# A change to a kernel

A Trainium2 kernel in raw Bass. Each change is traced through the code before it is run; then its result is given, and at the end why.

## The inputs

From the reference program:

~~~python
D_MODEL = 1024
BATCH = 1
SEQ = 256
DEPTH = 2
N_MIXERS = 3
N_HEADS = 8
HEAD_DIM = D_MODEL // N_HEADS
ROT_DIM = HEAD_DIM // 4
ROPE_THETA = 500000.0
MOBA_BLOCK = 256
MOBA_TOPK = 3
Q_CHUNK = 16
POOL_WINDOWS = (2, 4, 8, 16)
N_POOL_GROUPS = len(POOL_WINDOWS)
POOL_GROUP_DIM = D_MODEL // N_POOL_GROUPS
CONV_WIDTH = 3
D_FF = 4 * D_MODEL
NORM_EPS = 1e-6
NEG_INF = -1e30
DEPTH_2 = 1
N_MEM = 256
SSD_EXPAND = 2
D_INNER = SSD_EXPAND * D_MODEL
SSD_HEAD_DIM = 64
SSD_HEADS = D_INNER // SSD_HEAD_DIM
SSD_GROUPS = 4
SSD_STATE = 128
CONV_WIDTH_2 = 4
SSD_CHUNK = 128
XBC_DIM = D_INNER + 2 * SSD_GROUPS * SSD_STATE
MLA_HEADS = 16
QK_NOPE_DIM = 64
QK_ROPE_DIM = 32
QK_HEAD_DIM = QK_NOPE_DIM + QK_ROPE_DIM
V_HEAD_DIM = 64
Q_LORA_RANK = 384
KV_LORA_RANK = 256
ROPE_THETA_2 = 10000.0
Q_BLOCK = 128
XA_HEADS = 4
XA_HEAD_DIM = D_MODEL // XA_HEADS
N_EXPERT_GROUPS = 4
EXPERTS_PER_GROUP = 8
N_EXPERTS = N_EXPERT_GROUPS * EXPERTS_PER_GROUP
TOP_K = 2
D_EXPERT = 256
def setup_inputs(seed=0):
    out = dict(first_inputs(seed))
    for name, value in second_inputs(seed + 1).items():
        if name != "x":
            out[name + "_2"] = value
    return out
def setup_inputs(seed=0):
    import zlib
    import numpy as np
    out = dict(_drawn_inputs(seed))
    spreads = {}
    factors = {'conv_b_2': 2.972,
     'ssd_norm_2': 3.568,
     'q_a_norm_2': 5.51,
     'kv_a_norm_2': 8.0,
     'norm_xattn_2': 8.0,
     'norm_mem_2': 8.0,
     'norm_moe_2': 3.189,
     'b_router_group_2': 6.037,
     'b_router_expert_2': 7.08,
     'norm_final_2': 2.809}
    for name, (base, spread) in spreads.items():
        noise = np.random.default_rng([zlib.crc32(name.encode()), seed]).standard_normal(out[name].shape)
        drawn = base * np.exp(spread * noise) if base else spread * noise
        out[name] = jnp.asarray(drawn.astype(out[name].dtype))
    for name, factor in factors.items():
        out[name] = (out[name] * factor).astype(out[name].dtype)
    return out
~~~

## The kernel

This version passes the check below. Parts that the changes do not touch are left out, as marked.

~~~python
import math
from contextlib import ExitStack
import numpy as np
import concourse.bass as bass
from concourse import mybir
F32 = mybir.dt.float32
F32R = mybir.dt.float32r
BF16 = mybir.dt.bfloat16
I32 = mybir.dt.int32
ALU = mybir.AluOpType
ACT = mybir.ActivationFunctionType
AX_X = mybir.AxisListType.X
P = 128
TOK = 256
TB = TOK // P
D = 1024
KT = D // P
EPS = 1e-6
NEG = -1e30
H1 = 8
ROT = 32
DFF = 4096
FC = DFF // TOK
# ... lines 24 to 31 left out
MH, QK, NOPE, VH = 16, 96, 64, 64
# ... lines 33 to 37 left out
O_Z, O_XBC, O_DT = 0, DIN, DIN + XBC
# ... lines 39 to 41 left out
O_GS = O_KR + ROT
# ... lines 43 to 71 left out
A_MERGE, A_QH, A_KH, A_VH = 2048, 4096, 8192, 18432
A_XQ, A_XK, A_XV, A_MEM, A_MIN = 0, 2048, 4096, 8192, 10240
# ... lines 74 to 78 left out
M_UNITS, M_RAW, M_COLS, M_END = 0, 4096, 12288, 20480
# ... lines 80 to 121 left out
class Counts:
    def __init__(self):
        self.loads, self.fills, self.split, self.ordinal = {}, {}, [], {}
# ... lines 125 to 127 left out
    def load(self, key, freed_by=None, kind=None):
# ... lines 129 to 140 left out
    def done(self, key, halves=2):
        return 2 * self.ordinal[key] + halves
    def fill_each(self, stage, n, banks, units=None):
        for j in range(n):
            self.fill(banks[j % len(banks)], stage, j, units=units(j) if units else None)
# ... lines 146 to 155 left out
    def mlp(self, i):
        self.fill(2, "norm", 2 * i + 1)
        stage = f"mlp{i}"
# ... lines 159 to 165 left out
def plan():
# ... lines 167 to 197 left out
        for stage, first in (("z", 16), ("gates", 24)):
# ... lines 199 to 214 left out
    for j in range(4):
        c.fill(j % 2, "qh", j, units=c.done(("qb", j)))
        c.fill(4 + j % 2, "qr", j, units=c.done(("qb", j), 1))
    for j in range(2):
# ... lines 219 to 225 stand in the diff
    c.attention(LATENT)
    for j in range(4):
        c.load(("mout", j), kind="cols")
    c.fill_each("mout", 4, (0, 1, 6, 7), lambda j: c.done(("mout", j)))
    for j in range(4):
        c.load(("wo2", j), kind="cols")
    c.fill_each("wo2", 4, (4, 5), lambda j: c.done(("wo2", j)))
    c.fill_each("memT", 4, (0, 1, 2, 3))
    c.fill(0, "norm", 8)
    c.fill(0, "norm", 14)
    for stage, j in CROSSED_CHUNKS:
        c.load((stage, j), kind="k" if stage == "xkv" and j >= 4 else "cols")
# ... lines 238 to 256 left out
def build_two_blocks(nc, a, out):
    c = plan()
    W, FILL, SPLIT = c.loads, c.fills, c.split
    with ExitStack() as ctx:
# ... lines 261 to 284 left out
        rope_a = sb("rope_a", [P, 2, TOK])
# ... lines 286 to 299 left out
        with nc.sbuf_tensor("arena", [P, ARENA], F32) as arena:
# ... lines 301 to 303 left out
        with nc.sbuf_tensor("expert_cols", [P, M_END - M_COLS], F32R) as moe_cols:
# ... lines 305 to 311 left out
        xh = x_parts[:, 0:KT * TOK].rearrange("p (k t) -> p k t", k=KT)
        xl = x_parts[:, KT * TOK:].rearrange("p (k t) -> p k t", k=KT)
# ... lines 314 to 331 left out
        merged = at(A_MERGE, KT, TOK)
# ... lines 333 to 353 left out
        qh = at(A_QH, MH, TOK)
        kh = at(A_KH, MH, TOK)
        vh = at(A_VH, TB, D)
# ... lines 357 to 360 left out
        mem_in = at(A_MIN, TB, D)
        UNIT_ORDER = units_in_order()
# ... lines 363 to 392 left out
        before = cb_sb[:, 0:P]
        before_bits, ones_bits = (cb_sb[:, P + 64 * i:P + 64 * (i + 1)].bitcast(BF16) for i in range(2))
        mask_bits = kpe[:, 192:224].bitcast(BF16).rearrange("p (b e) -> p b e", b=TB)
        full = [sem(f"full{b}") for b in range(8)]
        made = [sem(f"made{b}") for b in range(8)]
        w_in = [sem(f"w_in{s}") for s in range(SLOTS)]
        s = {n: sem(n) for n in (
            "const_in", "rows_in", "x_in", "mem_in", "band_in", "pos_in", "par_in", "router_in", "zeros_set",
            "gain_in", "final_in", "back_in0", "back_in1", "unit_high", "unit_low", "unit_used", "scaled_x", "x_squared", "half_mean", "root_done",
            "rstd_ready", "masks_ready", "cleared", "nat_high", "nat_low", "sort_ready", "sorted_full", "sorted_high",
# ... lines 403 to 409 stand in the diff
            "folded", "fold_step", "acum_high", "acum_low", "row_ready",
            "conv_first", "col_ready", "y_scaled", "dve_both", "xt_ready", "xh_ready", "out_stored", "rt_sub",
            "rt_exp", "dt_u", "dt_e", "angle", "sines")}
        pair_in = [sem(f"pair_in{i}") for i in range(3)]
# ... lines 414 to 422 left out
        NORM = {
# ... lines 424 to 430 left out
            6: (qa, 3, "q_a_norm_2", 0, qa, None),
            7: (ckv, 2, "kv_a_norm_2", 0, ckv, None),
            14: (x, KT, "norm_xattn_2", 0, None, "wo2"),
        }
# ... lines 435 to 441 stand in the diff
        PIECES = {n: [(0, NORM[n][1])] if n in (6, 7) else [(k, k + 2) for k in range(0, NORM[n][1], 2)]
                  for n in NORM_ORDER if n != "merged"}
        SQ_NO, XN_NO, total, pieces = {}, {}, 0, 0
        for n in NORM_ORDER:
            XN_NO[n], SQ_NO[n] = total, pieces
            total += KT if n == "merged" else NORM[n][1]
            pieces += len(PIECES.get(n, ()))
        FOLDED = [1, 3, 8, 14]
        def norms_before(n):
            return [m for m in SPLIT_NORMS if m != "merged"].index(n)
# ... lines 452 to 474 left out
        def half_views(n, half):
            key, kind = SPLIT[n]
            slot = W[key][0]
            stage, j = key
# ... lines 479 to 493 left out
        def half_pieces(n, half):
            stage = SPLIT[n][0][0]
            _, src, high, low = half_views(n, half)
# ... lines 497 to 509 left out
        def _(sp):
            def rows_of(w, n):
                return w.rearrange("(k p) n -> p k n", p=P)[:, :, n]
            def wait_free(freed):
# ... lines 514 to 517 left out
                else:
                    b, _, n, _ = FILL[freed]
                    sp.wait_ge(full[b], n)
# ... lines 521 to 547 left out
            sp.dma_start(router_w[:, :, 0:EG], rows_of(a["w_router_group_2"][0], slice(0, EG))).then_inc(s["router_in"], 16)
            sp.dma_start(router_w[:, :, EG:], rows_of(a["w_router_expert_2"][0], slice(0, NE))).then_inc(s["router_in"], 16)
# ... lines 550 to 553 left out
            def mlp_loads(i):
                up = a["mlp_w_up"][i].rearrange("(k p) (c n) -> c p k n", p=P, n=TOK)
                down = a["mlp_w_down"][i].rearrange("(c k p) n -> c p k n", p=P, k=2)
                stage = f"mlp{i}"
                def up_down(it, n, parts=(0, 1), first=False):
                    for half in parts:
                        n0 = (2 * n - 1 + half) if n else 0
                        slot, _, freed = W[stage, n0]
                        if first:
                            wait_free(freed)
                        else:
                            sp.wait_ge(s["lo_ready"], it * 16 + 2 * (c.ordinal[stage, n0] - 3))
# ... lines 566 to 575 left out
                slot, _, freed = W[stage, 2 * FC - 1]
# ... lines 577 to 583 left out
            for j, (c0, n) in enumerate(((O_DT, SH + P), (O_QA + P, 2 * P), (O_KV, KLR), (O_KR, ROT))):
                load("win", j, rows_of(wi, slice(c0, c0 + n)), n)
            for j in WIN_ORDER[4:]:
                stage, first = ((O_XBC, 4), (O_Z, 16), (O_GS, 24))[j // 8 - 1 if j >= 16 else 0]
                at_column = stage + (j - first) * TOK
                load("win", j, rows_of(wi, slice(at_column, at_column + TOK)), TOK)
            for j in range(4):
                load("qb", j, rows_of(a["w_q_b_2"][0], slice(j * 4 * QK, (j + 1) * 4 * QK)), 4 * QK)
            for j in range(2):
                load("kvb", j, rows_of(a["w_kv_b_2"][0], slice(j * D, (j + 1) * D)), D)
            so = a["w_ssd_out_2"][0].rearrange("(c k p) n -> c p k n", p=P, k=2)
            for j in range(8):
                load("sout", j, so[j], D)
# ... lines 597 to 606 stand in the diff
            sp.dma_start(gain_pk[:], a["norm_moe_2"].rearrange("o (p k) -> p (o k)", p=P)).then_inc(s["gain_in"], 16)
            sp.dma_start(iota_row, a["consts"][:, C_N:]).then_inc(s["gain_in"], 16)
            wg, wu, wd = (a[name][0].rearrange("e (p k) n -> e p (k n)", p=P)
                          for name in ("w_exp_gate_2", "w_exp_up_2", "w_exp_down_2"))
            def which(n):
                if n < NE:
                    return slice(n, n + 1)
# ... lines 614 to 625 left out
            sp.wait_ge(s["units_done"], c.done(("xkv", 7)))
# ... lines 627 to 649 left out
        def _(pe):
            def open_bank(*key):
                b, n, _, _ = FILL[key]
                if n > 1:
                    pe.wait_ge(made[b], n - 1)
                return b
            def wait_made(*key):
                b, n, _, _ = FILL[key]
                pe.wait_ge(made[b], n)
            def weights(stage, j, k, n):
                slot, no, _ = W[stage, j]
                pe.wait_ge(w_in[slot], 16 * no)
                return ring[:, slot, 0:k * n].rearrange("p (k n) -> p k n", k=k)
            def norm_sum(n, squares=sq):
                tiles = NORM[n][1]
                b = open_bank("norm", n)
                for piece, (k0, k1) in enumerate(PIECES[n]):
                    pe.wait_ge(s["sq_ready"], SQ_NO[n] + piece + 1)
                    for k in range(k0, k1):
                        mm = pe.matmul(bank(b)[:, 0:TOK], ones, squares[:, k, :], start=(k == 0), stop=(k == tiles - 1))
                mm.then_inc(full[b], 1)
            def folded_sum(n, squares):
                b = open_bank("norm", n)
                pe.wait_ge(s["folded"], FOLDED.index(n) + 1)
                pe.matmul(bank(b)[:, 0:TOK], ones, squares[:, 0, :], start=True, stop=True).then_inc(full[b], 1)
            def column_of_row(*key):
# ... lines 676 to 680 left out
                mm.then_inc(full[b], 1)
# ... lines 682 to 688 left out
            def project(stage, j, key, src, parts=BOTH, n=TOK):
                b = open_bank(*key)
                w = weights(stage, j, KT, n)
                product(b, w, src, KT, parts).then_inc(full[b], 1)
# ... lines 693 to 696 left out
            def split_half(n, half, shift=0):
                _, _, high, low = half_views(n, half)
                pe.wait_ge(s["lo_ready"], shift + (2 * n + half + 1))
                return high, low
            def project_split(n, b, xn_from=None, shift=0, parts=(xh, xl), head_of=None):
                for m in range(2):
                    high, low = split_half(n, m, shift)
                    width = high.shape[2]
                    for k in range(KT):
                        if xn_from is not None and m == 0:
                            pe.wait_ge(s["xn_ready"], xn_from + k + 1)
                        if head_of is not None and m == 0:
                            wait_made("O", head_of(k))
                        mm = three(bank2(b)[0:width, m, :], high[:, k, :], low[:, k, :], parts[0][:, k, :],
                                   parts[1][:, k, :], k == 0, k == KT - 1)
                    mm.then_inc(s["units_done"], 1)
            def project_split_natural(n, b, parts=(xh, xl)):
                for half in range(2):
# ... lines 715 to 721 left out
                    mm.then_inc(s["units_done"], 1)
            def attention(at, scores, values, key_blocks, meanwhile=None):
                for i in range(at.heads + at.o_lag):
                    if i < at.heads:
                        b = open_bank("S", at.first + i)
                        scores(i, b).then_inc(full[b], 1)
                    n = i - at.t_lag
                    if 0 <= n < at.heads:
                        b = open_bank("T", at.first + n)
                        pe.wait_ge(s["p_ready"], P_NO[at] + (n + 1) * (1 if at.shared else 2))
# ... lines 732 to 735 left out
                        mm.then_inc(full[b], 1)
# ... lines 737 to 739 left out
                    if n >= 0:
# ... lines 741 to 744 left out
                        if n % at.pair == at.pair - 1:
                            mm.then_inc(full[b], 1)
            CAUSAL = ((0, 0), (P, P), (2 * P, 2 * P))
            CROSS = ((0, 0), (P, 2 * P), (2 * P, P), (3 * P, 3 * P))
            def mlp(i):
                stage = f"mlp{i}"
# ... lines 751 to 757 left out
                def down(it, n, last=False):
                    pe.wait_ge(s["hid_ready"], it * 4 + (FC * i + n + 1))
# ... lines 760 to 839 left out
            for half in range(2):
# ... lines 841 to 851 left out
                if half == 0:
# ... lines 853 to 858 left out
                    mm.then_inc(full[b], 1)
            pe.wait_ge(s["band_in"], 16)
            for g in range(4):
# ... lines 862 to 868 left out
                mm.then_inc(full[b], 1)
            mlp(1)
            banks = [open_bank("norm", n) for n in (4, 5)]
            for piece in range(KT // 2):
                for i, squares in enumerate((sq, sq_late)):
                    pe.wait_ge(s["sq_ready"], SQ_NO[5] + 2 * piece + i + 1)
                    for k in (2 * piece, 2 * piece + 1):
                        mm = pe.matmul(bank(banks[i])[:, 0:TOK], ones, squares[:, k, :], start=(k == 0), stop=(k == KT - 1))
                    if piece == KT // 2 - 1:
                        mm.then_inc(full[banks[i]], 1)
# ... lines 879 to 890 left out
            mm.then_inc(full[b], 1)
# ... lines 892 to 895 left out
            for g in range(NG):
                def decays(q):
# ... lines 898 to 902 left out
                    mm.then_inc(full[b], 1)
                def products():
# ... lines 905 to 912 left out
                    mm.then_inc(full[b], 1)
                    b = open_bank("bn", g)
                    pe.transpose(bank(b)[:, 0:P], xbc[:, ZT + g, 0:P], ident).then_inc(full[b], 1)
                def turn_inputs():
                    for ch in range(TB):
# ... lines 918 to 920 left out
                        mm.then_inc(full[b], 1)
                    decays(2)
                    decays(3)
                def state():
# ... lines 925 to 927 left out
                    pe.matmul(bank(b), bn_nat, xw, start=True, stop=True).then_inc(full[b], 1)
# ... lines 929 to 949 left out
                for half in range(2):
# ... lines 951 to 959 left out
                    mm.then_inc(full[b], 1)
            def ssd_out(i):
                if i < 16:
# ... lines 963 to 976 left out
                    mm.then_inc(s["units_done"], 1)
            pe.wait_ge(s["latent_low"], 1)
            for j in range(4):
                n = c.ordinal["qb", j]
                b, br = open_bank("qh", j), open_bank("qr", j)
                def no_rope(half):
                    _, high, low = half_pieces(n, half)[0]
# ... lines 984 to 993 left out
                mm.then_inc(s["units_done"], 1)
                no_rope(1).then_inc(s["units_done"], 1)
# ... lines 996 to 998 left out
            for part in range(4):
# ... lines 1000 to 1002 left out
                for tb in range(TB):
                    t = slice(tb * P, (tb + 1) * P)
                    key = ("vh", part // 2 * 2 + tb)
                    b = FILL[key][0] if part % 2 else open_bank(*key)
                    for k in range(2):
                        mm = three(bank2(b)[:, part % 2, :], xh[:, 3 + k, t], xl[:, 3 + k, t], high[:, k, 1], low[:, k, 1],
                                   k == 0, k == 1)
                    if part % 2:
                        mm.then_inc(full[b], 1)
                b = open_bank("kh", part)
                for m in range(2):
                    for k in range(2):
                        mc = slice(m * P, (m + 1) * P)
# ... lines 1016 to 1033 stand in the diff
                if j == 2:
                    pe.wait_ge(s["mem_in"], 16)
                    for i in range(4):
                        b = open_bank("memT", i)
                        for m in range(2):
                            for tb in range(TB):
                                mm = pe.transpose(bank2(b)[:, m, tb * P:(tb + 1) * P],
# ... lines 1041 to 1047 stand in the diff
            for j in range(4):
                project_split(c.ordinal["xkv", j], open_bank("xk", j), XN_NO[8] if j == 0 else None, parts=memory)
                if j == 1:
                    folded_sum(14, sq)
            def values_of(j):
                project_split_natural(c.ordinal["xkv", 4 + j], open_bank("xv", j), memory)
            def queries(j):
                project_split(c.ordinal["xq", j], open_bank("xq", j), XN_NO[14] if j == 0 else None)
# ... lines 1056 to 1078 left out
            def turn_x(j):
                wait_made("xo", j)
                for k in (2 * j, 2 * j + 1):
                    for tb in range(TB):
# ... lines 1083 to 1085 left out
                        if k % 4 == 3:
                            mm.then_inc(full[b], 1)
            def add_logits(j):
# ... lines 1089 to 1095 left out
                if j == KT // 2 - 1:
                    mm.then_inc(full[b], 1)
# ... lines 1098 to 1114 left out
            pe.matmul(bank(b)[:, 2 * NE:3 * NE], ones_bits, mask_bits[:, 1, :], start=False, stop=True,
                      skip_group_check=True).then_inc(full[b], 1)
# ... lines 1117 to 1142 left out
            def gate_up(n, units):
# ... lines 1144 to 1148 left out
                for u in units:
                    i, _, high, low = unit_views(n, u)
# ... lines 1151 to 1166 left out
            def down(n):
# ... lines 1168 to 1170 left out
                for k in range(2):
                    i, _, high, low = unit_views(n, 4 + k)
# ... lines 1173 to 1190 left out
        def _(act):
            def wait_full(*key):
                b, _, n, by_units = FILL[key]
                act.wait_ge(s["units_done"] if by_units else full[b], n)
                return b
            def wait_made(*key):
                b, n, _, _ = FILL[key]
                act.wait_ge(made[b], n)
            fed = [0]
            def high_half(n, half, it=0, body=0):
                slot, no, _ = W[SPLIT[n][0]]
# ... lines 1202 to 1204 left out
                if u >= UNITS:
                    act.wait_ge(s["units_done"], it * (2 * body) + (u - UNITS + 1))
                for src, high, _ in half_pieces(n, half):
                    ins = act.activation(high, src, ACT.Copy)
                ins.then_inc(s["hi_ready"], 1)
            def feed(halves=1):
                for _ in range(min(halves, 2 * len(SPLIT) - fed[0])):
                    high_half(fed[0] // 2, fed[0] % 2)
                    fed[0] += 1
# ... lines 1214 to 1224 stand in the diff
                        act.wait_ge(s["xt_ready"], KT * norms_before(n) + k + 1)
                    act.activation(PARTS.get(n, (xh, xl))[0][:, k, :], place[:, k, :], ACT.Copy,
                                   scale=0.5 if n == "merged" else 1.0).then_inc(s["xh_ready"], 1)
            def column_scaled(dst, *key):
# ... lines 1229 to 1232 left out
            def squares_late(n, halves):
                feed(halves)
                norm_parts(n)
                for j in range(KT // 2):
                    act.activation(sq_late[:, 2 * j:2 * j + 2, :], x[:, 2 * j:2 * j + 2, :],
                                   ACT.Square).then_inc(s["sq_ready"], 1)
            def squares(n, only=None):
                src, _, _, _, _, after = NORM[n]
                for j, (k0, k1) in enumerate(PIECES[n]):
# ... lines 1242 to 1253 left out
                    act.activation(sq[:, first + k0:first + k1, :], src[:, k0:k1, :],
                                   ACT.Square).then_inc(s["sq_ready"], 1)
            def root(n):
                b = wait_full("norm", n)
                if XN_NO[n]:
                    act.wait_ge(s["xn_ready"], XN_NO[n])
# ... lines 1260 to 1270 left out
            def attention(at, segments, high, meanwhile=None):
                prob, probT = PROB[at], PROB_T[at]
                for i in range(at.heads + at.o_lag):
                    if i < at.heads:
                        n = at.first + i
                        act.wait_ge(s["att_max"], 2 * (n + 1))
                        for e, (c0, c1) in enumerate(segments):
                            act.activation(prob[:, i % at.bufs, c0:c1], prob[:, i % at.bufs, c0:c1], ACT.Exp,
                                           bias=smax[:, n % 3, e:e + 1],
                                           accum_out=ssum[:, n % 3, e:e + 1]).then_inc(s["exp_done"], 1)
                    n = i - at.t_lag
                    if 0 <= n < at.heads:
                        if n >= at.t_bufs:
                            wait_full("O", at.lead(n - at.t_bufs))
# ... lines 1285 to 1294 left out
                    if n >= 0 and n % at.pair == at.pair - 1:
                        b = wait_full("O", at.lead(n))
# ... lines 1297 to 1307 left out
            def rope1_back(p):
                act.wait_ge(s["roped"], p + 1)
                for q in range(2):
                    j = 2 * p + q
                    act.activation(qk[0:ROT, 2 * j:2 * j + 2, :], rope_raw[q * ROT:(q + 1) * ROT, p % 2],
                                   ACT.Copy).then_inc(s["rope_done"], 1)
            for j in range(8):
# ... lines 1315 to 1318 left out
                if j >= 4 and j % 2 == 0:
                    act.wait_ge(s["rope_done"], j - 2)
# ... lines 1321 to 1339 left out
            def mlp_hidden(i):
                u, first = FILL[f"mlp{i}", "first"]
                def step(it, n, last=False):
# ... lines 1343 to 1346 left out
                    act.wait_ge(s["units_done"], it * 16 + 2 * (first + (2 * n - 1 if n else 0)) + 2)
# ... lines 1348 to 1378 left out
            for j in range(KT // 2):
                wait_made("mlp1y", j)
                act.activation(sq[:, 2 * j:2 * j + 2, :], x[:, 2 * j:2 * j + 2, :], ACT.Square).then_inc(s["sq_ready"], 1)
                for k in (2 * j, 2 * j + 1):
                    ins = act.activation(sq_late[:, k, :], x[:, k, :], ACT.Square, scale=col("norm_final", k))
                ins.then_inc(s["sq_ready"], 1)
# ... lines 1385 to 1390 left out
            act.wait_ge(s["xn_ready"], XN_NO[5])
# ... lines 1392 to 1417 left out
            for j in range(12):
# ... lines 1419 to 1426 left out
                if j == 5:
                    act.wait_ge(s["xn_ready"], XN_NO[6])
# ... lines 1429 to 1450 left out
            for g in range(NG):
# ... lines 1452 to 1487 left out
                if g == NG - 1:
                    act.activation(xh[:, 0:3, :], qa, ACT.Copy).then_inc(s["latent_high"], 1)
                    act.activation(xh[:, 3:5, :], ckv, ACT.Copy).then_inc(s["latent_high"], 1)
# ... lines 1491 to 1494 left out
            for j in range(4):
                if j == 0:
                    act.wait_ge(s["y_ready"], 2 * NG)
                b = wait_full("qh", j)
                act.activation(heads_of(qh, j)[:, :, 0, :], bank2(b)[0:NOPE], ACT.Copy)
                act.activation(heads_of(qh, j)[:, :, 1, :], bank2(b)[NOPE:P], ACT.Copy).then_inc(made[b], 1)
# ... lines 1501 to 1510 left out
            def z_high(j):
                if j >= 2:
                    act.wait_ge(s["units_done"], c.done(("sout", j - 2)))
                act.wait_ge(s["xn_ready"], XN_NO[10] + 2 * j + 2)
                act.activation(hid_h[:, j % 2, :].rearrange("p (k t) -> p k t", k=2), zs[:, 2 * j:2 * j + 2, :],
                               ACT.Copy).then_inc(s["z_high"], 1)
            for part in range(4):
                if part % 2 == 0:
                    b = wait_full("kh", part)
                    act.activation(heads_of(kh, part)[:, :, 0, :], bank2(b)[0:NOPE], ACT.Copy)
                    act.activation(heads_of(kh, part)[:, :, 1, :], bank2(b)[NOPE:P], ACT.Copy).then_inc(made[b], 1)
                else:
                    for tb in range(TB):
                        copy_out(vh[:, tb, part // 2 * 512:(part // 2 + 1) * 512], "vh", part // 2 * 2 + tb, view=bank)
# ... lines 1525 to 1529 left out
                    z_high(i // 2 + 1)
                feed(1)
            attention(LATENT, CAUSAL, one_tile, between2)
# ... lines 1533 to 1540 stand in the diff
            norm_parts(8)
            feed(4)
            squares(14)
            for j in range(4):
# ... lines 1545 to 1548 left out
                if j == 2:
                    norm_parts(14)
# ... lines 1551 to 1565 left out
            def unit_high(i):
                n, u = UNIT_ORDER[i]
                _, src, high, _ = unit_views(n, u)
# ... lines 1569 to 1670 left out
        def _(dve):
            steps = [0]
            def link(ins):
                steps[0] += 1
                ins.then_inc(s["dve_step"], 1)
                dve.wait_ge(s["dve_step"], steps[0])
            def wait_full(*key):
                b, _, n, by_units = FILL[key]
                dve.wait_ge(s["units_done"] if by_units else full[b], n)
                return b
            def wait_made(*key):
                b, n, _, _ = FILL[key]
                dve.wait_ge(made[b], n)
# ... lines 1684 to 1689 left out
            def feed(halves=1):
                for _ in range(min(halves, 2 * len(SPLIT) - fed[0])):
                    low_half(fed[0] // 2, fed[0] % 2)
                    fed[0] += 1
# ... lines 1694 to 1700 stand in the diff
                dve.tensor_tensor(low[:, k, :], PLACE.get(n, sq)[:, k, :], high[:, k, :].bitcast(F32),
                                  ALU.subtract).then_inc(s["xn_ready"], 1)
            def low_parts(n):
                for k in range(KT):
                    low_part(n, k)
            def scaled_norm(n):
                src, tiles, gain, first, _, _ = NORM[n]
# ... lines 1708 to 1712 left out
            def norm_parts(n, gain, inverse):
                for k in range(KT + 1):
                    if k < KT:
                        dve.scalar_tensor_tensor(sq[:, k, :], x[:, k, :], gain(k), inverse,
                                                 ALU.mult, ALU.mult).then_inc(s["xt_ready"], 1)
                    if k:
                        low_part(n, k - 1)
            def norm(n, halves=0, tail=0):
                src, tiles, gain, first, dst, _ = NORM[n]
# ... lines 1722 to 1724 left out
                if n not in SPLIT_NORMS:
                    for k in range(tiles):
                        dve.scalar_tensor_tensor(dst[:, k, :], src[:, k, :], col(gain, first + k), std[:, 1, :],
                                                 ALU.mult, ALU.mult).then_inc(s["xn_ready"], 1)
# ... lines 1729 to 1736 left out
            def add_to_x(stage, j):
                b = wait_full(stage, j)
# ... lines 1739 to 1746 left out
            def rope1(p):
# ... lines 1748 to 1750 left out
                r, t = slice(0, 2 * ROT), rope_raw[:, p % 2]
                link(turn_pairs(t, rope_a[r], rope_b[r], pair_bcast(sin_t[r, :]), pair_bcast(cos_t[r, :])))
                dve.tensor_tensor(t, rope_a[r], rope_b[r], ALU.add).then_inc(s["roped"], 1)
            def rope_key():
                wait_made("small", 3)
                r = slice(64, 64 + ROT)
                link(turn_pairs(kpe[r, :], rope_a[r, 0, :], rope_b[r, 0, :], sin_t[r, :], cos_t[r, :]))
                dve.tensor_tensor(kpe[r, :], rope_a[r, 0, :], rope_b[r, 0, :], ALU.add).then_inc(s["kpe_roped"], 1)
            def rope2(j):
                b = wait_full("qr", j)
# ... lines 1761 to 1774 stand in the diff
                prob = PROB[at]
                norm_lag = at.t_lag - 1
                for i in range(at.heads + at.low_lag):
                    if i < at.heads:
                        n, buf = at.first + i, i % at.bufs
                        b = wait_full("S", n)
# ... lines 1781 to 1788 left out
                        wait_made("S", n)
                        for e, (c0, c1) in enumerate(segments):
                            dve.tensor_reduce(smax[:, n % 3, e:e + 1], prob[:, buf, c0:c1], AX_X, ALU.max,
                                              negate=True).then_inc(s["att_max"], 1)
# ... lines 1793 to 1795 left out
                    if 0 <= j < at.heads:
                        n, buf = at.first + j, j % at.bufs
                        dve.wait_ge(s["exp_done"], 2 * (n + 1))
# ... lines 1799 to 1803 left out
                        for e, (c0, c1) in enumerate(segments[0:1] if at.shared else segments):
                            dve.tensor_scalar(prob[:, buf, c0:c1], prob[:, buf, c0:c1], srec[:, n % 3, e:e + 1],
                                              None, ALU.mult).then_inc(s["p_ready"], 1)
# ... lines 1807 to 1809 left out
                    if n >= 0 and n % at.pair == at.pair - 1:
                        b = wait_full("O", at.lead(n))
# ... lines 1812 to 1880 left out
            def mlp_square(i):
                u, first = FILL[f"mlp{i}", "first"]
                def step(it, n, last=False):
# ... lines 1884 to 1892 left out
                    dve.tensor_tensor(hid_l[:, b, :], sgate[:, b, :], hid_h[:, b, :].bitcast(F32),
                                      ALU.subtract).then_inc(s["hid_ready"], 1)
# ... lines 1895 to 1957 left out
            for k in range(KT):
                dve.scalar_tensor_tensor(x[:, k, :], x[:, k, :], col("norm_final", k), std[:, 1, :],
                                         ALU.mult, ALU.mult).then_inc(s["xn_ready"], 1)
# ... lines 1961 to 2035 left out
            def gated_y(g):
                for half in range(2):
# ... lines 2038 to 2048 left out
                    dve.tensor_tensor(zt, rope_a[:], zt, ALU.mult).then_inc(s["y_ready"], 1)
# ... lines 2050 to 2057 left out
            def z_scaled(j):
                dve.wait_ge(s["y_ready"], j + 1)
                for k in (2 * j, 2 * j + 1):
                    dve.scalar_tensor_tensor(zs[:, k, :], zs[:, k, :], col("ssd_norm_2", k), inverse_of(j // 2),
                                             ALU.mult, ALU.mult).then_inc(s["xn_ready"], 1)
# ... lines 2063 to 2067 left out
            def latent_norm(n):
                src, tiles, gain, first, dst, _ = NORM[n]
# ... lines 2070 to 2072 left out
                for k in range(tiles):
                    dve.scalar_tensor_tensor(dst[:, k, :], src[:, k, :], col(gain, first + k), inverse,
                                             ALU.mult, ALU.mult).then_inc(s["xn_ready"], 1)
            wait_made("dtT", 0)
            for g in range(NG):
# ... lines 2078 to 2114 left out
                if g == NG - 1:
                    for i, (k0, k1, src) in enumerate(((0, 3, qa), (3, 5, ckv))):
                        dve.wait_ge(s["latent_high"], i + 1)
                        dve.tensor_tensor(xl[:, k0:k1, :], src, xh[:, k0:k1, :].bitcast(F32),
                                          ALU.subtract).then_inc(s["latent_low"], 1)
# ... lines 2120 to 2127 stand in the diff
                dve.tensor_copy(four[:, :, 0, :], bank2(b)[0:NOPE])
                dve.tensor_copy(four[:, :, 1, :], bank2(b)[NOPE:P]).then_inc(made[b], 1)
# ... lines 2130 to 2139 stand in the diff
                if i in (0, 4, 8):
                    ssd_rstd(i // 4 + 1)
                if i % 2 == 0 and i < 14:
                    z_low(i // 2 + 1)
                if i % 2 and i < 12:
                    z_scaled((i + 3) // 2)
            attention(LATENT, CAUSAL, float(QK) ** -0.5, True, one_tile, between2, early2)
            feed(1)
            for j in range(4):
                b = wait_full("souty", j)
                dve.scalar_tensor_tensor(merged[:, 2 * j:2 * j + 2, :], gates[:, 2 * j:2 * j + 2, :], 1.0, bank2(b),
                                         ALU.add, ALU.mult).then_inc(made[b], 1)
            for j in range(4):
                feed(2 if j < 3 else 0)
                b = wait_full("mout", j)
# ... lines 2155 to 2158 left out
                wait_made("mout", j)
# ... lines 2160 to 2178 left out
            def unit_low(i):
                _, src, high, low = unit_views(*UNIT_ORDER[i])
# ... lines 2181 to 2387 left out
        def _(pool):
            def wait_full(*key):
                b, _, n, _ = FILL[key]
                pool.wait_ge(full[b], n)
            def wait_made(*key):
                b, n, _, _ = FILL[key]
                pool.wait_ge(made[b], n)
            folds = [0]
            def fold(n, squares):
                pool.wait_ge(s["sq_ready"], SQ_NO[n] + KT // 2)
# ... lines 2398 to 2404 left out
                ins.then_inc(s["folded"], 1)
            fold(1, sq_late)
            fold(3, sq_late)
            pool.wait_ge(s["y_ready"], 2 * NG)
# ... lines 2409 to 2418 stand in the diff
                pool.wait_ge(s["places_ready"], 1)
                for tb in range(TB):
                    for choice in range(2):
                        i = 4 * late + choice * TB + tb
# ... lines 2423 to 2463 left out
~~~

## The check

Each version is built for the chip and then run in the instruction-level simulator with its race detector on. The run must end, and the outputs must be finite and agree with the reference within bounds. A version can fail by a data race, a semaphore race, a deadlock, NaN or inf, wrong values, a read of memory that it has not written, or a refusal by the build. The simulator fills memory that was never written with NaN and refuses most reads of bytes that still belong to an earlier tile.

## Change 1, to the kernel above

~~~diff
--- before.py
+++ after.py
@@ -219,7 +219,7 @@
         c.load(("kvb", j), kind="cols")
     for j in range(4):
         c.fill(j % 2, "kh", j, units=c.done(("kvb", j // 2), 1 + j % 2))
-    c.fill_each("vh", 4, (4, 5))
+    c.fill_each("vh", 4, (2, 3))
     for j in range(8):
         c.load(("sout", j), kind="cols")
     c.fill_each("souty", 4, (4, 5, 6, 7), lambda j: c.done(("sout", 7), 1 + j // 2))
@@ -403,7 +403,7 @@
             "sorted_low", "windows_ready", "window_high", "window_low", "ids_ready", "places_ready", "more_ready",
             "silu_done", "act_done", "act_full", "act_high", "act_low", "y_copied", "final_sums", "final_root",
             "final_ready", "before_ready", "nat_copied",
-            "sq_ready", "xn_ready", "dve_step", "att_max", "exp_done", "p_ready", "rope_done", "hid_ready",
+            "sq_ready", "xn_ready", "dve_step", "att_max", "exp_done", "p_ready", "rope_done", "queries_roped", "queries_moved0", "queries_moved1", "hid_ready",
             "gate_silu", "z_high", "z_low", "srec_ready", "p_second", "dt_ready", "conv_done", "xw_ready", "cs_ready", "ea_ready", "dec_ready",
             "m_ready", "y_ready", "z_tanh", "ssd_roots", "kpe_copied", "kpe_roped", "rope_raw", "roped", "tables_moved", "hi_ready",
             "lo_ready", "units_done", "hid_high", "o_high", "both_ready", "latent_high", "latent_low",
@@ -435,7 +435,8 @@
         SPLIT_NORMS = [0, 1, 2, 3, 5, "merged", 8, 14]
         PLACE = {"merged": merged, 8: mem}
         PARTS = {8: (mem_high, mem_low)}
-        READ_UNTIL = {"merged": ("mout", 3), 14: ("wo2", 3)}
+        PARTS["merged"] = tuple(moe_cols[:, (2 + i) * KT * TOK:(3 + i) * KT * TOK].rearrange("p (k t) -> p k t", k=KT)
+                                for i in range(2))
         for g in range(NG):
             NORM[10 + g] = (zs[:, 4 * g:4 * g + 4, :], 4, "ssd_norm_2", 4 * g, zs[:, 4 * g:4 * g + 4, :], None)
         NORM_ORDER = [0, 1, 2, 3, 5, 4, 6, 7, 10, 11, 12, 13, "merged", 8, 14]
@@ -597,10 +598,6 @@
             late_weights = {"mout": "w_mla_out_2", "wo2": "w_o_2", "xkv": "w_xkv_2", "xq": "w_xq_2", "xo": "w_xo_2"}
             for stage, j in ([("mout", j) for j in range(4)] + [("wo2", j) for j in range(4)] + CROSSED_CHUNKS
                              + [("xo", j) for j in range(4)]):
-                if (stage, j) == ("xkv", 0):
-                    b, _, n_o, _ = FILL["O", H1 + MH - 2]
-                    sp.wait_ge(full[b], n_o)
-                    sp.dma_start(mem_in, a["mem_2"].rearrange("a (b p) d -> p (a b) d", p=P)).then_inc(s["mem_in"], 16)
                 load(stage, j, rows_of(a[late_weights[stage]][0], slice(j * TOK, (j + 1) * TOK)), TOK)
             b, _, n_o, _ = FILL["O", H1 + MH + XH - 1]
             sp.wait_ge(full[b], n_o)
@@ -1016,18 +1013,22 @@
                         mm = three(bank2(b)[:, m, :], high[:, k, 0, mc], low[:, k, 0, mc], xh[:, 3 + k, :], xl[:, 3 + k, :], k == 0, k == 1)
                 mm.then_inc(s["units_done"], 1)
             def scores2(h, b):
+                if h % 4 == 0:
+                    wait_made("kh", h // 4)
                 pe.matmul(bank(b)[:, 0:P], qh[0:QK, h, 0:P], kh[0:QK, h, 0:P], start=True, stop=True)
                 return pe.matmul(bank(b)[:, P:3 * P], qh[0:QK, h, P:TOK], kh[0:QK, h, :], start=True, stop=True)
             def values2(h, b, pt):
+                if h % 8 == 0:
+                    for tb in range(TB):
+                        wait_made("vh", h // 8 * 2 + tb)
                 o = bank(b)[64 * (h % 2):64 * (h % 2) + 64, :]
                 pe.matmul(o[:, 0:TOK], vh[:, 0, h * VH:(h + 1) * VH], pt[:, 0:TOK], start=True, stop=False,
                           skip_group_check=True)
                 return pe.matmul(o[:, P:TOK], vh[:, 1, h * VH:(h + 1) * VH], pt[:, TOK:TOK + P],
                                  start=False, stop=True, skip_group_check=True)
-            pe.wait_ge(s["rope_done"], 8 + MH)
+            for i in range(2):
+                pe.wait_ge(s[f"queries_moved{i}"], 8 * MH)
             pe.wait_ge(s["kpe_copied"], 16)
-            for key in (("kh", 2), ("kh", 3), ("vh", 2), ("vh", 3)):
-                wait_made(*key)
             attention(LATENT, scores2, values2, CAUSAL, ssd_out)
             for j in range(4):
                 project_split(c.ordinal["mout", j], open_bank("mout", j), head_of=None if j else lambda k: H1 + 2 * k)
@@ -1041,7 +1042,8 @@
                                                   mem_in[:, tb, (2 * i + m) * P:(2 * i + m + 1) * P], ident)
                         mm.then_inc(full[b], 1)
             for j in range(4):
-                project_split(c.ordinal["wo2", j], open_bank("wo2", j), XN_NO["merged"] if j == 0 else None)
+                project_split(c.ordinal["wo2", j], open_bank("wo2", j), XN_NO["merged"] if j == 0 else None,
+                              parts=PARTS["merged"])
                 if j == 0:
                     folded_sum(8, sq)
             memory = mem_high, mem_low
@@ -1214,11 +1216,9 @@
             def copy_out(dst, *key, view=None):
                 b = wait_full(*key)
                 act.activation(dst, view(b) if view else bank2(b), ACT.Copy).then_inc(made[b], 1)
-            def norm_parts(n):
-                if n in READ_UNTIL:
-                    act.wait_ge(s["units_done"], c.done(READ_UNTIL[n]))
+            def norm_parts(n, k0=0, k1=KT):
                 place = PLACE.get(n, sq)
-                for k in range(KT):
+                for k in range(k0, k1):
                     if n == "merged":
                         act.wait_ge(s["y_ready"], 2 * NG + k // 2 + 1)
                     else:
@@ -1533,8 +1533,9 @@
             feed(6)
             for j in range(4):
                 copy_out(mem[:, 2 * j:2 * j + 2, :], "memT", j)
+            norm_parts("merged", 0, 6)
             squares(8)
-            norm_parts("merged")
+            norm_parts("merged", 6, KT)
             feed(4)
             root(8)
             feed(2)
@@ -1694,7 +1695,8 @@
             def low_part(n, k):
                 dve.wait_ge(s["xh_ready"], KT * SPLIT_NORMS.index(n) + k + 1)
                 if n == "merged":
-                    dve.scalar_tensor_tensor(xl[:, k, :], merged[:, k, :], 0.5, xh[:, k, :].bitcast(F32),
+                    high, low = PARTS[n]
+                    dve.scalar_tensor_tensor(low[:, k, :], merged[:, k, :], 0.5, high[:, k, :].bitcast(F32),
                                              ALU.mult, ALU.subtract).then_inc(s["xn_ready"], 1)
                     return
                 high, low = PARTS.get(n, (xh, xl))
@@ -1761,14 +1763,12 @@
                 if j == 0:
                     dve.wait_ge(s["y_ready"], 2 * NG)
                     dve.wait_ge(s["tables_moved"], 2)
-                else:
-                    dve.wait_ge(s["rope_done"], 8 + 4 * j)
+                if j >= 2:
+                    dve.wait_ge(s[f"queries_moved{j % 2}"], 64)
                 a, t = rope_a[:, j % 2, :], rope_b[:, j % 2, :]
                 turn_pairs(bank(b)[:, 0:TOK], a, t, sin_t[:], cos_t[:]).then_inc(made[b], 1)
                 wait_made("qr", j)
-                for q in range(4):
-                    r = slice(q * ROT, (q + 1) * ROT)
-                    dve.tensor_tensor(qh[NOPE:QK, 4 * j + q, :], a[r], t[r], ALU.add).then_inc(s["rope_done"], 1)
+                dve.tensor_tensor(a, a, t, ALU.add).then_inc(s["queries_roped"], 1)
             outputs = [0]
             def attention(at, segments, scale, masked, low, meanwhile=None, early=None):
                 w = segments[-1][1]
@@ -2120,8 +2120,8 @@
                 feed(2)
             gated_y(NG - 1)
             for j in range(4):
+                rope2(j)
                 feed(2)
-                rope2(j)
             def keys_out(part):
                 b = wait_full("kh", part)
                 four = kh[0:NOPE, 4 * part:4 * part + 4, :].rearrange("p (m e) t -> p m e t", e=2)
@@ -2130,10 +2130,10 @@
             keys_out(1)
             ssd_rstd(0)
             z_scaled(0)
-            z_scaled(1)
             feed(2)
             z_low(0)
             keys_out(3)
+            z_scaled(1)
             def early2(i):
                 feed(1)
             def between2(i):
@@ -2409,10 +2409,17 @@
             pool.wait_ge(s["kpe_roped"], 1)
             kb = kpe[64:64 + ROT, :].rearrange("p (o t) -> p o t", o=1).to_broadcast([ROT, MH, TOK])
             pool.dma_start(kh[64:64 + ROT, :, :], kb).then_inc(s["kpe_copied"], 16)
+            for j in range(4):
+                pool.wait_ge(s["queries_roped"], j + 1)
+                for q in range(4):
+                    pool.dma_start(qh[NOPE:QK, 4 * j + q, :], rope_a[q * ROT:(q + 1) * ROT, j % 2, :]).then_inc(
+                        s[f"queries_moved{j % 2}"], 16)
             pool.wait_ge(s["zeros_set"], 1)
             blank = zeros[:].bitcast(F32).rearrange("p (j n) -> p j n", j=1).to_broadcast([P, D // TOK, TOK])
             for rows in range(0, 2 * TOK, P):
                 pool.dma_start(ytab[rows:rows + P, :].rearrange("p (j n) -> p j n", n=TOK), blank).then_inc(s["cleared"], 16)
+            wait_full("S", H1 + MH - 1)
+            pool.dma_start(mem_in, a["mem_2"].rearrange("a (b p) d -> p (a b) d", p=P)).then_inc(s["mem_in"], 16)
             fold(8, sq)
             fold(14, sq)
             def gather(late):
~~~

### Trace

1. The hunks, in order.
   - `vh` PSUM fills move from banks 4, 5 to banks 2, 3.
   - Semaphores `queries_roped`, `queries_moved0` and `queries_moved1` are added.
   - `READ_UNTIL` goes. `PARTS["merged"]` becomes two F32R views of `moe_cols`, columns 4096..6144 and 6144..8192.
   - SP loses the `mem_in` load and its wait on the last latent `O`.
   - PE waits for `kh` and `vh` per head group, and on `queries_moved{i}` instead of `rope_done`.
   - `wo2` reads `PARTS["merged"]`.
   - ACT `norm_parts` takes a range, with merged tiles 0..5 before `squares(8)` and 6..7 after.
   - DVE `low_part` writes the new low view. `rope2` adds in place in `rope_a`, and `feed(2)` follows it. `z_scaled(1)` moves after `keys_out(3)`.
   - Pool moves 16 query tiles by DMA and loads `mem_in` after the last latent `S`.

2. `vh` banks. Part 0 opens keys 0 and 1 (banks 2, 3), and part 1 finishes them. Part 2 opens keys 2 and 3, where `open_bank` waits for `made` of keys 0 and 1, given by `copy_out`. The two halves of a bank are separate groups, each finished before the next starts there. Could an earlier or later user of banks 2, 3 collide? Every printed fill passes through `open_bank`, which waits `made[b] >= n-1`, and the plan lists `vh` before `attention(LATENT)`, as PE issues it. Banks 4, 5 now go from `qr` to `souty`, whose `open_bank` waits for the `made` of `turn_pairs`. Plan and program agree.

3. Query DMA counts. Each j issues four DMAs of 16, so 64 per j. `queries_moved0` takes j=0 and j=2, `queries_moved1` takes j=1 and j=3; each ends at 128 = `8 * MH`. The Trainium skill's DMA page warns that two DMAs sharing a semaphore make partial counts ambiguous. Could `rope2(2)` see 64 before all of j=0 has landed? The j=2 DMAs wait for `queries_roped >= 3`, incremented only after `rope2(2)` has passed its wait. So 64 means exactly the four DMAs of j=0, and the final 128 is the full total.

4. `rope_a` and `rope_b` reuse. j=0 writes index 0 after `y_ready >= 2*NG`, which covers `gated_y`. `turn_pairs` increments `made[b]`, `wait_made("qr", j)` follows, then `tensor_tensor(a, a, t)` overwrites a elementwise at equal addresses. Pool reads `rope_a[q*32:(q+1)*32, j%2]` after `queries_roped >= j+1`. j=2 rewrites index 0 only after 64 on `queries_moved0`, which also implies the j=0 add has finished with t. j=3 does the same on index 1. A later writer of `rope_a` that is not ordered after the last DMAs would race with them, but no printed line after `rope2(3)` names `rope_a`.

5. Destination `qh[64:96, 4j+q, :]`. The source has 32 partitions by 256, so the shapes agree. ACT writes only rows 0:64 of `qh`, so rows do not overlap. The `kh` DMA beside it is of the same kind. PE waits 128 on both semaphores before attention. The ACT half of `qh` is covered because `kh` 0 and 1 open banks 0, 1 only after the `qh` 2 and 3 copies.

6. `rope2(j)` now precedes its `feed(2)`. Could DVE wait for a product whose low half it has not made? Let F be low halves fed beyond the start of `qb` before the loop. The loop adds 8. `keys_out(1)` needs all 8 `qb` halves and 2 of `kvb`, with no feed between, so the passing code shows F >= 2. `rope2(j)` waits for `c.done(("qb", j), 1)`, whose product needs both low halves of chunk j, 2j+2 in all, and F+2j >= 2j+2 are fed. For j=0 this is 2 against 2; for j=3, 8 against 8. No cycle. Pool's `y_ready` and `kpe_roped` waits are met by DVE work before the loop, so j=2 is not blocked there either.

7. `z_scaled(1)` after `keys_out(3)`. Does `keys_out(3)` need ACT to have passed `z_high(1)`? It waits for PE part 3, which needs `vh` 0 and 1 copied and `kh` 1 made. The printed ACT code reaches `z_high(i//2+1)` only in `between2`, inside attention, and `z_scaled(1)` is before DVE's attention. `z_low(0)` needs only tiles from `z_scaled(0)`.

8. PE waits. `scores2` at h=0, 4, 8, 12 waits `kh` 0, 1, 2, 3, four heads each. `values2` at h=0 waits `vh` 0, 1, the first 512 columns; h=8 waits `vh` 2, 3. Heads 7 and 15 end at columns 512 and 1024. `kpe_copied` remains. Every read has its writer.

9. `mem_in` occupies arena 10240..12288, the upper half of `kh` (8192..12288). Is the last `S` enough where the last `O` was used? `kh` is read only by `scores2`, and matmuls complete in program order per the Trainium skill's TensorE page, so `full` of `S` 23 means all `kh` reads are over. The `kh` writers precede through the waits of step 8. `vh` is at 18432. PE waits `mem_in >= 16`, from one DMA. Pool reaches it after waits that do not depend on memory norms, and SP's following loads keep their `load` waits.

10. `PARTS["merged"]`. With `M_COLS` 12288 as the arena position, high is 16384..18432 and low is 18432..20480, the latter being `vh`. Could low overwrite `vh` while values are read? Low waits `xh_ready`, ACT's high waits `y_ready` for merged tiles, and those follow `mout` products, issued after all latent values. Closed. The old contents of 16384..18432 and the place of `mem_high` and `mem_low` are in left-out lines; no conflict is printed.

11. Removed `READ_UNTIL`. `mout` still reads `xh`/`xl`, but merged parts no longer go there. Norm 14 writes them only after DVE has normalised the x that `wo2` updated, hence after `mout`. `wo2` no longer reads `xh`/`xl`, so that wait protected nothing else.

12. ACT order. Tiles 0..5 wait `y_ready` up to `2*NG+3`, supplied by `mout` 0..2. memT copies come first; PE issues them after `mout` 2 with `mem_in` already free to load. Tiles 6, 7 need `mout` 3, whose high halves preceded the old `norm_parts` too, as that code waited on `mout` 3. `squares(8)` writes `sq`, which merged does not read. `xh_ready` order stays merged 0..7, then norm 8.

13. Weighing. No printed fault is certain or possible on some schedule. The riskiest new access is Pool's DMA from `rope_a` against its rewrite, closed by `dve.wait_ge(s[f"queries_moved{j % 2}"], 64)`. The remaining doubt is the unseen owner of arena 16384..18432. The forecast is a pass.

Verdict before the run: it passes the check (chance of passing: 79 in 100).

### Result

The version passed the check. It also gave the right result on a Trainium2 chip.

## Why change 1 passed

A near version failed with a semaphore race:

~~~text
SemaphoreRace: DVE (I-14170) waits for semaphore $174 queries_moved >= 64, which can be met by Pool (I-16136) (incremented it to 16), Pool (I-16137) (incremented it to 32), Pool (I-16138) (incremented it to 48), Pool (I-16139) (incremented it to 64) and also by Pool (I-16137) (incremented it to 32), Pool (I-16138) (incremented it to 48), Pool (I-16139) (incremented it to 64), Pool (I-16141) (incremented it to 80): on hardware the wait may pass after either.
~~~

From that version to this one:

~~~diff
--- before.py
+++ after.py
@@ -404,5 +404,5 @@
             "silu_done", "act_done", "act_full", "act_high", "act_low", "y_copied", "final_sums", "final_root",
             "final_ready", "before_ready", "nat_copied",
-            "sq_ready", "xn_ready", "dve_step", "att_max", "exp_done", "p_ready", "rope_done", "queries_roped", "queries_moved", "hid_ready",
+            "sq_ready", "xn_ready", "dve_step", "att_max", "exp_done", "p_ready", "rope_done", "queries_roped", "queries_moved0", "queries_moved1", "hid_ready",
             "gate_silu", "z_high", "z_low", "srec_ready", "p_second", "dt_ready", "conv_done", "xw_ready", "cs_ready", "ea_ready", "dec_ready",
             "m_ready", "y_ready", "z_tanh", "ssd_roots", "kpe_copied", "kpe_roped", "rope_raw", "roped", "tables_moved", "hi_ready",
@@ -1027,5 +1027,6 @@
                 return pe.matmul(o[:, P:TOK], vh[:, 1, h * VH:(h + 1) * VH], pt[:, TOK:TOK + P],
                                  start=False, stop=True, skip_group_check=True)
-            pe.wait_ge(s["queries_moved"], 16 * MH)
+            for i in range(2):
+                pe.wait_ge(s[f"queries_moved{i}"], 8 * MH)
             pe.wait_ge(s["kpe_copied"], 16)
             attention(LATENT, scores2, values2, CAUSAL, ssd_out)
@@ -1764,5 +1765,5 @@
                     dve.wait_ge(s["tables_moved"], 2)
                 if j >= 2:
-                    dve.wait_ge(s["queries_moved"], 64 * (j - 1))
+                    dve.wait_ge(s[f"queries_moved{j % 2}"], 64)
                 a, t = rope_a[:, j % 2, :], rope_b[:, j % 2, :]
                 turn_pairs(bank(b)[:, 0:TOK], a, t, sin_t[:], cos_t[:]).then_inc(made[b], 1)
@@ -2413,5 +2414,5 @@
                 for q in range(4):
                     pool.dma_start(qh[NOPE:QK, 4 * j + q, :], rope_a[q * ROT:(q + 1) * ROT, j % 2, :]).then_inc(
-                        s["queries_moved"], 16)
+                        s[f"queries_moved{j % 2}"], 16)
             pool.wait_ge(s["zeros_set"], 1)
             blank = zeros[:].bitcast(F32).rearrange("p (j n) -> p j n", j=1).to_broadcast([P, D // TOK, TOK])
~~~

The place most easily broken is the reuse of `rope_a`. Pool reads `rope_a[q * ROT:(q + 1) * ROT, j % 2, :]` by DMA, and `rope2(j + 2)` rewrites the same index. `dve.wait_ge(s[f"queries_moved{j % 2}"], 64)` keeps it right. The four DMAs of j=0 give `queries_moved0` exactly 64. Those of j=2 wait for `queries_roped` 3, which `rope2(2)` gives only after that wait. No other increment can meet the 64; j=1 and j=3 are alike on `queries_moved1`.

The near version had one `queries_moved` and waited for `64 * (j - 1)`, which is 64 at j=2. By then the four DMAs of j=1 could be in flight too, since `queries_roped` 2 comes from `rope2(1)`, before that wait. The message names this: 64 can be met by I-16136 to I-16139, or by a set that omits I-16136 and includes I-16141 (likely the first DMA of j=1). The wait could pass while a j=0 DMA still reads `rope_a`.

PE's final wait for 128 on each semaphore asks for the full total, which no partial set reaches.

The trace in hindsight. The forecast was right. Steps 3 and 4 decided it: 64 on `queries_moved0` means the four DMAs of j=0, because those of j=2 are held behind `rope2(2)`. The near version's message confirms that this was the live risk. Step 10 rested on left-out lines for the owner of arena 16384 to 18432 and the place of `mem_high` and `mem_low`; step 6 took its starting count of fed halves from the passing code; step 4 relied on no printed later writer of `rope_a`. The pass, in the simulator and on the chip, shows no failure from these in the runs made.

To carry over. When DMAs read alternating buffers and a wait guards the reuse, check that the count awaited cannot be filled by the other buffer's DMAs in flight; a separate semaphore per buffer, with the next round held behind the wait, closes it.
